# A change to a kernel

A Trainium2 kernel in Tile for eight cores. Each change is traced through the code before it is run; then its result is given, and at the end why.

## The inputs

From the reference program:

~~~python
D_MODEL = 1024
BATCH = 1
SEQ = 1024
DEPTH = 1
CHUNK = 64
EPS = 1e-6
DN_HEADS = 4
DN_DK = 128
DN_DV = 128
DN_QK_W = DN_HEADS * DN_DK
DN_V_W = DN_HEADS * DN_DV
DN_QKV_W = 2 * DN_QK_W + DN_V_W
CONV_WIDTH = 4
SWA_Q_HEADS = 8
SWA_KV_HEADS = 2
SWA_HEAD_DIM = 64
SWA_Q_W = SWA_Q_HEADS * SWA_HEAD_DIM
SWA_KV_W = SWA_KV_HEADS * SWA_HEAD_DIM
SWA_WINDOW = 128
SWA_WINDOW_CHUNKS = SWA_WINDOW // CHUNK
PEER_HEADS = 8
PEER_N_KEYS = 128
PEER_N_EXPERTS = PEER_N_KEYS * PEER_N_KEYS
PEER_D_KEY = 256
PEER_D_HALF = PEER_D_KEY // 2
PEER_TOPK = 16
PEER_TOKEN_BLOCK = 128
IN_SIZES = (DN_QKV_W, DN_HEADS, DN_HEADS, DN_V_W, SWA_Q_W, SWA_KV_W, SWA_KV_W, D_MODEL, D_MODEL)
IN_WIDTH = sum(IN_SIZES)
kernel_name = 'hybrid_deltanet_swa_peer_block'
_drawn_inputs = setup_float32
def setup_float32(seed: int = 0) -> dict:
    key = jax.random.key(0)
    ks = jax.random.split(key, 24)
    f32 = jnp.float32
    L = DEPTH
    D = D_MODEL
    def nrm(k, shape, scale):
        return jax.random.normal(k, shape, f32) * scale
    dt = jnp.exp(jax.random.uniform(ks[8], (L, DN_HEADS), f32, math.log(1e-3), math.log(1e-1)))
    return {
        'x': nrm(ks[0], (BATCH, SEQ, D), 1.0),
        'c': nrm(ks[1], (BATCH, D), 1.0),
        'ada_w': nrm(ks[2], (L, D, 6 * D), 0.5 * D ** -0.5),
        'ada_b': nrm(ks[3], (L, 6 * D), 0.02),
        'norm1_gain': 1.0 + nrm(ks[4], (L, D), 0.02),
        'w_in': nrm(ks[5], (L, D, IN_WIDTH), D ** -0.5),
        'conv_w': nrm(ks[6], (L, DN_QKV_W, CONV_WIDTH), CONV_WIDTH ** -0.5),
        'dn_a_log': jnp.log(jax.random.uniform(ks[7], (L, DN_HEADS), f32, 1.0, 16.0)),
        'dn_dt_bias': dt + jnp.log(-jnp.expm1(-dt)),
        'dn_out_gain': 1.0 + nrm(ks[9], (L, DN_DV), 0.02),
        'swa_sinks': nrm(ks[10], (L, SWA_Q_HEADS), 1.0),
        'w_dn_up': nrm(ks[11], (L, DN_V_W, D), DN_V_W ** -0.5),
        'w_swa_up': nrm(ks[12], (L, SWA_Q_W, D), SWA_Q_W ** -0.5),
        'w_out': nrm(ks[13], (L, D, D), D ** -0.5),
        'norm2_gain': 1.0 + nrm(ks[14], (L, D), 0.02),
        'peer_w_q': nrm(ks[15], (L, D, PEER_HEADS * PEER_D_KEY), D ** -0.5),
        'peer_sub_keys': nrm(ks[16], (L, PEER_HEADS, 2, PEER_N_KEYS, PEER_D_HALF), PEER_D_HALF ** -0.5),
        'peer_u': nrm(ks[17], (L, PEER_N_EXPERTS, D), D ** -0.5),
        'peer_v': nrm(ks[18], (L, PEER_N_EXPERTS, D), PEER_HEADS ** -0.5),
        'final_gain': 1.0 + nrm(ks[19], (D,), 0.02),
    }
def setup_float32(seed=0):
    import zlib
    import numpy as np
    out = dict(_drawn_inputs(seed))
    spreads = {}
    factors = {'ada_b': 3.793,
     'norm1_gain': 8.0,
     'dn_out_gain': 8.0,
     'swa_sinks': 8.0,
     'norm2_gain': 51.134,
     'final_gain': 7.845}
    for name, (base, spread) in spreads.items():
        noise = np.random.default_rng([zlib.crc32(name.encode()), seed]).standard_normal(out[name].shape)
        drawn = base * np.exp(spread * noise) if base else spread * noise
        out[name] = __import__('jax').numpy.asarray(drawn.astype(out[name].dtype))
    for name, factor in factors.items():
        out[name] = (out[name] * factor).astype(out[name].dtype)
    return out
def setup_inputs():
    return {k: jnp.asarray(v).astype(jnp.bfloat16) for k, v in setup_float32(0).items()}
~~~

## The kernel

This version passes the check below. Parts that the changes do not touch are left out, as marked.

~~~python
from contextlib import ExitStack
import ml_dtypes
import numpy as np
import concourse.bass as bass
from concourse import mybir
F32, BF, F16 = mybir.dt.float32, mybir.dt.bfloat16, mybir.dt.float16
I32, U32, U16 = mybir.dt.int32, mybir.dt.uint32, mybir.dt.uint16
ACT = mybir.ActivationFunctionType
ALU = mybir.AluOpType
AX = mybir.AxisListType.X
GROUPS = [list(range(8))]
ALL8 = ("core_a", "core_b", "hbm")
EPS = 1e-6
def input_shard_spec():
    return {
        "ada_w": (None, None, ALL8),
        "ada_b": (None, ALL8),
        "peer_u": (None, ALL8, None),
        "peer_v": (None, ALL8, None),
    }
def _consts():
    p = np.arange(128)[:, None]
# ... lines 23 to 39 left out
    flags[0, :, 1] = 1.0
    return cbf, cf16, cf32, flags
def kernel(tc, ins, outs):
    nc = tc.nc
    out = outs[0]
    pid = nc.partition_id()
    half = pid // 4
    head = pid % 4
    mm = nc.tensor.matmul
    act = nc.scalar.activation
    V = nc.vector
    G = nc.gpsimd
    with ExitStack() as top:
        cp = top.enter_context(tc.tile_pool(name="cp", bufs=1))
        psp = top.enter_context(tc.tile_pool(name="psp", bufs=8, space=bass.MemoryType.PSUM))
        def bank(shape, dt=F32):
            n = int(np.prod(shape[1:]))
            t = psp.tile([128, 2048 // mybir.dt.size(dt)], dt, tag="bank", name="bank")
            ap = t[:, 0:n]
            if len(shape) == 3:
                ap = ap.rearrange("p (a b) -> p a b", a=shape[1])
            return ap
        ncopy = [0]
        def evac(o, i):
            ncopy[0] += 1
            if ncopy[0] % 2:
                V.tensor_copy(o, i)
            else:
                nc.scalar.copy(o, i)
        a_cbf, a_cf16, a_cf32, a_fl = _consts()
        cbf = cp.tile([128, 640], BF, name="cbf")
        cf16 = cp.tile([128, 512], F16, name="cf16")
        cf32 = cp.tile([128, 384], F32, name="cf32")
        flg = cp.tile([128, 2], F32, name="flg")
        vec = cp.tile([32, 128], BF, name="vec")
        p1 = ExitStack()
        pa = p1.enter_context(tc.tile_pool(name="pa", bufs=1))
        pz = p1.enter_context(tc.tile_pool(name="pz", bufs=2))
        pw = p1.enter_context(tc.tile_pool(name="pw", bufs=4))
        pfx = ExitStack()
        pf = pfx.enter_context(tc.tile_pool(name="pf", bufs=1))
        pex = ExitStack()
        pe = pex.enter_context(tc.tile_pool(name="pe", bufs=1, side="right"))
        ada = pe.tile([128, 8, 768], BF, name="ada")
# ... lines 84 to 95 left out
        id16, maskd, masko, iota = (cf16[:, i * 128:(i + 1) * 128] for i in range(4))
        id32, triu, ones32 = (cf32[:, i * 128:(i + 1) * 128] for i in range(3))
        mhalf = cp.tile([128, 8], F32, name="mhalf")
        G.memset(mhalf[:], -0.5)
        xh = pe.tile([128, 5, 1024], BF, name="xh")
# ... lines 101 to 105 left out
        wqkv = pf.tile([128, 8, 384], BF, name="wqkv")
        for ct in range(3):
            nc.sync.dma_start(wqkv[:, :, ct * 128:(ct + 1) * 128], win[:, :, bass.ds(ct * 512 + head * 128, 128)])
        wab = pf.tile([128, 8, 8], BF, name="wab")
        nc.scalar.dma_start(wab[:], win[:, :, 1536:1544])
        cw = pa.tile([128, 3, 4], BF, name="cw")
        for ct in range(3):
            nc.scalar.dma_start(cw[:, ct, :], ins["conv_w"][0][bass.ds(ct * 512 + head * 128, 128), :])
        adt = pa.tile([128, 8], BF, name="adt")
        nc.scalar.dma_start(adt[:, 0:4], ins["dn_a_log"][0, :].partition_broadcast(128))
        nc.scalar.dma_start(adt[:, 4:8], ins["dn_dt_bias"][0, :].partition_broadcast(128))
        snk = pa.tile([128, 8], BF, name="snk")
        nc.scalar.dma_start(snk[:], ins["swa_sinks"][0, :].partition_broadcast(128))
        gdn128 = pa.tile([128, 128], BF, name="gdn128")
        nc.scalar.dma_start(gdn128[:], ins["dn_out_gain"][0, :].partition_broadcast(128))
        xown = cp.tile([128, 1024], BF, name="xown")
        nc.scalar.dma_start(xown[:], xin[bass.ds(pid * 128, 128), :])
        fgb = cp.tile([128, 1024], BF, name="fgb")
        nc.scalar.dma_start(fgb[:], ins["final_gain"][:].partition_broadcast(128))
        def wblock(c0, n):
            t = pw.tile([128, 4096], BF, tag="wblk", name="wblk")
            v = t[:, 0:8 * n].rearrange("p (a b) -> p a b", a=8)
            nc.sync.dma_start(v, win[:, :, c0:c0 + n])
            return v
        pvec = bank([128, 30], BF)
        nc.tensor.transpose(pvec, vec[0:30, :], id_bf[0:30, 0:30])
        vT = cp.tile([128, 30], F32, name="vT")
        V.tensor_copy(vT[:], pvec)
        sc = pa.tile([128, 8], F16, name="sc")
# ... lines 135 to 139 left out
        modo = cp.tile([128, 6], F32, name="modo")
        V.tensor_tensor(modo[:], pmod, vT[:, 24:30], ALU.add)
        modr = cp.tile([128, 8, 6], F32, name="modr")
        def allgather(dst, src, pat):
            with tc.collective(replica_groups=GROUPS, shared_outs=[dst], sems=1) as cc:
                (recv,) = cc.sems
                inc = cc.remote_dma_broadcast_einops(dst, src, remote_sem=recv, repeat=pat)
                cc.wait_inc(recv, inc, acquire=[dst])
        def alltoall(dst, src, pat):
            with tc.collective(replica_groups=GROUPS, shared_outs=[dst], sems=1) as cc:
                (recv,) = cc.sems
                inc = cc.remote_dma_broadcast_einops(dst, src, remote_sem=recv, rearrange=pat)
                cc.wait_inc(recv, inc, acquire=[dst])
        allgather(modr[:], modo[:], "R p f -> S p R f")
        mod = modr[:].rearrange("p a b -> p (a b)")
        gs1 = cp.tile([128, 8], F32, name="gs1")
        V.scalar_tensor_tensor(gs1[:], mod[:, 8:16], 1.0, vT[:, 8:16], ALU.add, ALU.mult)
        gs2 = cp.tile([128, 8], F32, name="gs2")
        V.scalar_tensor_tensor(gs2[:], mod[:, 32:40], 1.0, vT[:, 16:24], ALU.add, ALU.mult)
        hT = pf.tile([128, 8, 576], F16, name="hT")
        ptb = [bank([128, 2, 512], F16) for _ in range(4)]
        pth = bank([128, 8, 64], F16)
        ssq = pa.tile([128, 5], F32, name="ssq")
        rs = pa.tile([128, 5], F32, name="rs")
        for i in range(5):
            n = 64 if i == 0 else 128
            xi = xh[0:n, i, :]
            junk = pe.tile([128, 1024], BF, tag="junk", name="junk", bufs=2)
# ... lines 168 to 173 left out
            xn = pe.tile([128, 1024], F16, tag="xn", name="xn", bufs=2)
# ... lines 175 to 180 left out
        for k in range(8):
            if k % 2:
                act(hT[:, k, 64:576], ptb[k // 2][:, k % 2, :], ACT.Identity, bias=mod[:, k:k + 1], scale=gs1[:, k:k + 1])
                act(hT[:, k, 0:64], pth[:, k, :], ACT.Identity, bias=mod[:, k:k + 1], scale=gs1[:, k:k + 1])
            else:
                V.tensor_scalar(hT[:, k, 64:576], ptb[k // 2][:, k % 2, :], gs1[:, k:k + 1], mod[:, k:k + 1], ALU.mult, ALU.add)
                V.tensor_scalar(hT[:, k, 0:64], pth[:, k, :], gs1[:, k:k + 1], mod[:, k:k + 1], ALU.mult, ALU.add)
        hO = pa.tile([128, 8, 192], F16, name="hO")
        G.tensor_copy(hO[:], hT[:, :, bass.ds(head * 128, 192)])
        diag = pf.tile([128, 12, 128], BF, name="diag")
        for ct in range(3):
            for j in range(4):
                G.tensor_scalar(diag[:, ct * 4 + j, :], id_bf, cw[:, ct, j:j + 1], None, ALU.mult)
        pab = bank([128, 4, 8])
        for c in range(4):
            for k in range(8):
                mm(pab[:, c, :], hT[:, k, 64 + c * 128:192 + c * 128], wab[:, k, :], start=k == 0, stop=k == 7)
        abs_ = pa.tile([128, 4, 8], F32, name="abs_")
        V.tensor_copy(abs_[:], pab)
        av = pa.tile([128, 4], F32, name="av")
        bv = pa.tile([128, 4], F32, name="bv")
        hd = pa.tile([128, 2], F32, name="hd")
# ... lines 203 to 206 left out
        beta = pa.tile([128, 4], F32, name="beta")
        nbeta = pa.tile([128, 4], F32, name="nbeta")
# ... lines 209 to 213 left out
        for ct in range(3):
# ... lines 215 to 219 left out
            pre = pf.tile([128, 516], F16, name=f"pre{ct}")
            V.tensor_scalar(pre[:, 0:3], phalo[:, ct, 0:3], flg[:, 0:1], None, ALU.mult)
            evac(pre[:, 3:515], pp)
            pc = bank([128, 512])
            for j in range(4):
                mm(pc, diag[:, ct * 4 + j, :], pre[:, j:j + 512], start=j == 0, stop=j == 3)
            y = pf.tile([128, 512], F16, name=f"yT{ct}")
            act(y[:], pc, ACT.Silu)
            yT.append(y)
        sp1 = pa.tile([128, 4], F32, name="sp1")
        sp2 = pa.tile([128, 4], F32, name="sp2")
        ld = pa.tile([128, 4], F32, name="ld")
        V.tensor_scalar(av[:], av[:], hd[:, 1:2], None, ALU.add)
        V.scalar_tensor_tensor(sp1[:], av[:], -1.0, av[:], ALU.mult, ALU.min)
        act(sp1[:], sp1[:], ACT.Exp)
        act(sp2[:], sp1[:], ACT.Ln, bias=1.0)
        V.scalar_tensor_tensor(sp2[:], av[:], 0.0, sp2[:], ALU.max, ALU.add)
        ea = pa.tile([128, 1], F32, name="ea")
        act(ea[:], hd[:, 0:1], ACT.Exp)
        V.tensor_scalar(ld[:], sp2[:], ea[:, 0:1], -1.0, ALU.mult, ALU.mult)
        onesbf = cp.tile([128, 128], BF, name="onesbf")
        G.memset(onesbf[:], 1.0)
        epst = cp.tile([128, 2], F32, name="epst")
# ... lines 243 to 245 left out
        for ct in range(2):
            sq = pf.tile([128, 512], BF, name=f"sq{ct}")
# ... lines 248 to 250 left out
            lr = pf.tile([128, 512], F32, name=f"lr{ct}")
            act(lr[:], pq, ACT.Ln, bias=epst[:, 0:1])
            if ct == 0:
                act(lr[:], lr[:], ACT.Exp, scale=-0.5, bias=epst[:, 1:2])
            else:
                act(lr[:], lr[:], ACT.Exp, scale=-0.5)
            n = pa.tile([128, 512], F16, name=f"nT{ct}")
            V.tensor_tensor(n[:], yT[ct][:], lr[:], ALU.mult)
            nT.append(n)
        qT, kT = nT
        vTt = yT[2]
        pkn = bank([128, 4, 128], F16)
        pvn = bank([128, 4, 128], F16)
        for c in range(4):
            nc.tensor.transpose(pkn[:, c, :], kT[:, c * 128:(c + 1) * 128], id16)
            nc.tensor.transpose(pvn[:, c, :], vTt[:, c * 128:(c + 1) * 128], id16)
        kN = pa.tile([128, 4, 128], F16, name="kN")
        vN = pa.tile([128, 4, 128], F16, name="vN")
# ... lines 269 to 273 left out
        gg = pa.tile([128, 16], F32, name="gg")
        V.tensor_scalar(gg[:, 0:4], pg[:, 0:4], -1.0, None, ALU.mult)
        V.tensor_tensor(gg[:, 4:8], pg[:, 4:8], gg[:, 0:4], ALU.add)
        eg = pa.tile([128, 12], F32, name="eg")
# ... lines 278 to 286 left out
        eG = pa.tile([128, 512], F32, name="eG")
        act(eG[:], pgb.rearrange("p a b -> p (a b)"), ACT.Exp)
        gam = pa.tile([128, 4, 128], F32, name="gam")
        for c in range(4):
            act(gam[:, c, :], pgm[:, c, :], ACT.Exp, bias=gg[:, c:c + 1])
        qdT = pa.tile([128, 512], F16, name="qdT")
        V.tensor_tensor(qdT[:], qT[:], eG[:], ALU.mult)
        ke = pa.tile([128, 4, 128], F16, name="ke")
        kd = pa.tile([128, 4, 128], F16, name="kd")
# ... lines 296 to 304 left out
        tz = pa.tile([128, 4, 128], F16, name="tz")
        for c in range(4):
            V.scalar_tensor_tensor(tz[:, c, :], pgr[:, c, :], nbeta[:, c:c + 1], gam[:, c, :], ALU.mult, ALU.mult)
        aT = pa.tile([128, 4, 128], F16, name="aT")
        V.tensor_tensor(aT[:], pqk, gam[:], ALU.mult)
        def ztile(tag):
            return pz.tile([128, 4, 128], F16, tag=tag, name=tag, bufs=1 if tag in ("zo", "Pt", "Wt", "TT") else 2)
        def bc4(m):
            return m.unsqueeze(1).to_broadcast([128, 4, 128])
        z, zo = ztile("z"), ztile("zo")
        V.tensor_tensor(z[:], tz[:], bc4(maskd), ALU.mult)
        G.tensor_tensor(zo[:], tz[:], bc4(masko), ALU.mult)
        P = ztile("P")
        G.tensor_tensor(P[:], z[:], bc4(id16), ALU.add)
        def transp4(src, tag):
            pt = bank([128, 4, 128], F16)
            for c in range(4):
                nc.tensor.transpose(pt[:, c, :], src[:, c, :], id16)
            t = ztile(tag)
            evac(t[:], pt)
            return t
        def mul4(pairs, tag):
            pt = bank([128, 4, 128])
            for c in range(4):
                for i, (a, b) in enumerate(pairs):
                    mm(pt[:, c, :], a if a is id16 else a[:, c, :], b[:, c, :], start=i == 0, stop=i == len(pairs) - 1)
            t = ztile(tag)
            evac(t[:], pt)
            return t
        zt = transp4(z, "zt")
        for lvl in range(5):
# ... lines 336 to 339 left out
            P = mul4([(id16, P), (zt, P)], "P")
        Pt = transp4(P, "Pt")
        Wt = mul4([(zo, Pt)], "Wt")
        TT = mul4([(id16, P), (Wt, P)], "TT")
# ... lines 344 to 348 left out
        u2 = pa.tile([128, 4, 256], F32, name="u2")
# ... lines 350 to 352 left out
        wT = pa.tile([128, 4, 128], F16, name="wT")
        nc.scalar.copy(wT[:], pwt)
        st32 = pz.tile([128, 256], F32, tag="st32", name="st32")
        st16 = pz.tile([128, 256], F16, tag="st16", name="st16")
# ... lines 357 to 359 left out
        ol = pa.tile([128, 4, 128], F32, name="ol")
        rT = pa.tile([128, 4, 128], F16, name="rT")
        for c in range(4):
# ... lines 363 to 365 left out
            vn = pz.tile([128, 256], F16, tag="vn", name="vn")
# ... lines 367 to 374 left out
            n16 = pz.tile([128, 256], F16, tag="st16", name="st16")
            V.scalar_tensor_tensor(n16[:], st32[:], eg[:, 4 + c:5 + c], ps2, ALU.mult, ALU.add)
            if c < 3:
                n32 = pz.tile([128, 256], F32, tag="st32", name="st32")
                V.scalar_tensor_tensor(n32[:], st32[:], eg[:, 4 + c:5 + c], ps2, ALU.mult, ALU.add)
                st32 = n32
            st16 = n16
            nc.scalar.copy(ol[:, c, :], po[:, 0:128])
            nc.scalar.copy(rT[:, c, :], po[:, 128:256])
        sall = pa.tile([128, 8, 128], F16, name="sall")
        allgather(sall[:], st16[:, 0:128], "R p f -> S p R f")
        sin = pa.tile([128, 128], F16, name="sin")
        V.tensor_scalar(sin[:].unsqueeze(1), sall[:, bass.ds(head, 1), :], flg[:, 0:1], None, ALU.mult)
        osend = pa.tile([128, 8, 128], F16, name="osend")
        G.memset(osend[:], 0.0)
        pof = bank([128, 4, 128])
        for c in range(4):
            mm(pof[:, c, :], rT[:, c, :], sin[:], start=True, stop=True)
        V.tensor_tensor(osend[:, bass.ds(half * 4, 4), :], pof, ol[:], ALU.add)
        orcv = pa.tile([128, 8, 128], F16, name="orcv")
        alltoall(orcv[:], osend[:], "R p S f -> S p R f")
        pex.close()
        pfx.close()
        pr_ = top.enter_context(tc.tile_pool(name="pr_", bufs=1, side="right", reuse_waits="tile"))
        UT = pr_.tile([128, 16, 8, 128], BF, tag="UT", name="UT")
        pl = p1.enter_context(tc.tile_pool(name="pl", bufs=1, reuse_waits="tile"))
# ... lines 401 to 406 left out
        sqT = pl.tile([128, 4, 128], F16, name="sqT")
# ... lines 408 to 413 left out
        skT = pl.tile([128, 2, 2, 192], F16, name="skT")
# ... lines 415 to 422 left out
        sv = pl.tile([128, 2, 128], F16, name="sv")
# ... lines 424 to 426 left out
        smask = pl.tile([128, 192], BF, name="smask")
        V.scalar_tensor_tensor(smask[:], swh, flg[:, 1:2], swm, ALU.mult, ALU.add)
        nmx = pl.tile([128, 8], F32, name="nmx")
        den = pl.tile([128, 8], F32, name="den")
        snf = pl.tile([128, 8], F32, name="snf")
# ... lines 432 to 441 left out
        ngm = pl.tile([128, 8], F32, name="ngm")
        V.tensor_scalar(ngm[:], nmx[:], -1.0, None, ALU.mult)
        pr = pl.tile([128, 8, 192], F16, name="pr")
# ... lines 445 to 448 left out
        es = pl.tile([128, 8], F32, name="es")
# ... lines 450 to 453 left out
        prT = pl.tile([128, 8, 2, 128], F16, name="prT")
        G.memset(prT[64:128, :, 1, :], 0.0)
        for hb in range(2):
            pt0 = bank([128, 4, 128], F16)
            pt1 = bank([128, 4, 128], F16)
            for h in range(4):
                nc.tensor.transpose(pt0[:, h, :], pr[:, hb * 4 + h, 0:128], id16)
                nc.tensor.transpose(pt1[0:64, h, :], pr[:, hb * 4 + h, 128:192], id16)
            evac(prT[:, hb * 4:hb * 4 + 4, 0, :], pt0)
            evac(prT[0:64, hb * 4:hb * 4 + 4, 1, :], pt1[0:64])
        pos = bank([128, 8, 64])
        for h in range(8):
            kv = slice((h // 4) * 64, (h // 4 + 1) * 64)
            mm(pos[:, h, :], prT[:, h, 0, :], sv[:, 0, kv], start=True, stop=False)
            mm(pos[:, h, :], prT[:, h, 1, :], sv[:, 1, kv], start=False, stop=True)
        osw = pl.tile([128, 8, 64], F16, name="osw")
        V.tensor_tensor(osw[:], pos, den[:].unsqueeze(2).to_broadcast([128, 8, 64]), ALU.mult)
        oswT = pl.tile([128, 4, 128], F16, name="oswT")
        pt = bank([128, 4, 128], F16)
        oswf = osw[:].rearrange("p a b -> p (a b)")
        for i in range(4):
            nc.tensor.transpose(pt[:, i, :], oswf[:, i * 128:(i + 1) * 128], id16)
        evac(oswT[:], pt)
        def tok_proj(c0):
            w = wblock(c0, 512)
            p = bank([128, 512])
            for k in range(8):
                mm(p, hO[:, k, 64:192], w[:, k, :], start=k == 0, stop=k == 7)
            return p
        pzz = tok_proj(1544)
        zth = pl.tile([128, 512], F32, name="zth")
        gz = pl.tile([128, 4, 128], F32, name="gz")
# ... lines 486 to 489 left out
        sgd = pl.tile([128, 1024], F32, name="sgd")
        sgs = pl.tile([128, 1024], F32, name="sgs")
# ... lines 492 to 496 left out
        def wstream(src, shape):
            t = pw.tile([128, 4096], BF, tag="wblk", name="wst")
            v = t[:].rearrange("p (a b) -> p a b", a=shape[0])
            nc.sync.dma_start(v, src)
            return v
        wsu = wstream(ins["w_swa_up"][0].rearrange("(k p) c -> p k c", p=128), (4, 1024))
        for n in range(2):
# ... lines 504 to 507 left out
        g1b = pl.tile([128, 1024], F32, name="g1b")
        g2b = cp.tile([128, 1024], F32, name="g2b")
        for (dst, base) in ((g1b, 16), (g2b, 40)):
            for n in range(2):
                p = bank([128, 4, 128])
                for i in range(4):
                    mm(p[:, i, :], mod[:, base + n * 4 + i:base + n * 4 + i + 1].to_broadcast([128, 128]), id32, start=True, stop=True)
                evac(dst[:, n * 512:(n + 1) * 512], p.rearrange("p a b -> p (a b)"))
        sk = pl.tile([128, 16, 128], BF, name="sk")
        nc.sync.dma_start(sk[:], ins["peer_sub_keys"][0].rearrange("h p n d -> n (h p) d"))
        sbT = pl.tile([128, 16, 128], BF, name="sbT")
        for i in range(2):
# ... lines 520 to 535 left out
        osq = pl.tile([128, 4, 128], F32, name="osq")
        V.tensor_tensor(osq[:], oh, oh, ALU.mult)
        oss = pl.tile([128, 4], F32, name="oss")
# ... lines 539 to 542 left out
        og = pl.tile([128, 4, 128], F16, name="og")
        V.tensor_tensor(og[:], osq[:], oss[:].unsqueeze(2).to_broadcast([128, 4, 128]), ALU.mult)
        ogT = pl.tile([128, 4, 128], F16, name="ogT")
        pt = bank([128, 4, 128], F16)
# ... lines 547 to 549 left out
        mg = pl.tile([128, 1024], F16, name="mg")
        mgT = pl.tile([128, 8, 128], F16, name="mgT")
        for n in range(2):
# ... lines 553 to 556 left out
            V.tensor_tensor(sgd[:, s], p, sgd[:, s], ALU.mult)
            V.tensor_tensor(mg[:, s], sgd[:, s], sgs[:, s], ALU.add)
            pt = bank([128, 4, 128], F16)
            for i in range(4):
                nc.tensor.transpose(pt[:, i, :], mg[:, n * 512 + i * 128:n * 512 + (i + 1) * 128], id16)
            evac(mgT[:, n * 4:n * 4 + 4, :], pt)
        x1 = cp.tile([128, 1024], F32, name="x1")
        xss = cp.tile([128, 4], F32, name="xss")
        for n in range(2):
            s = slice(n * 512, (n + 1) * 512)
            p = bank([128, 512])
            for k in range(8):
                mm(p, mgT[:, k, :], wou[n][:, k, :], start=k == 0, stop=k == 7)
            V.tensor_tensor(x1[:, s], p, g1b[:, s], ALU.mult)
            V.tensor_tensor(x1[:, s], x1[:, s], xown[:, s], ALU.add)
            act(sgd[:, s], x1[:, s], ACT.Square, accum_out=xss[:, n:n + 1])
        V.tensor_tensor(xss[:, 2:3], xss[:, 0:1], xss[:, 1:2], ALU.add)
        V.tensor_scalar(xss[:, 2:3], xss[:, 2:3], 1.0 / 1024, EPS, ALU.mult, ALU.add)
        G.tensor_tensor(xss[:, 3:4], xss[:, 2:3], mhalf[:, 0:1], ALU.pow)
        h2n = pl.tile([128, 1024], F16, name="h2n")
        V.tensor_scalar(h2n[:], x1[:], xss[:, 3:4], None, ALU.mult)
        h2T = cp.tile([128, 8, 128], F16, name="h2T")
        for n in range(2):
            pt = bank([128, 4, 128], F16)
            for i in range(4):
                k = n * 4 + i
                nc.tensor.transpose(pt[:, i, :], h2n[:, k * 128:(k + 1) * 128], id16)
            for i in range(4):
                k = n * 4 + i
                if i % 2:
                    act(h2T[:, k, :], pt[:, i, :], ACT.Identity, bias=mod[:, 24 + k:25 + k], scale=gs2[:, k:k + 1])
                else:
                    V.tensor_scalar(h2T[:, k, :], pt[:, i, :], gs2[:, k:k + 1], mod[:, 24 + k:25 + k], ALU.mult, ALU.add)
        h2A = cp.tile([128, 8, 1024], F16, name="h2A")
        allgather(h2A[:], h2T[:].rearrange("p a b -> p (a b)"), "R p f -> S p R f")
        scs = cp.tile([128, 16, 128], F32, name="scs")
        wqv = ins["peer_w_q"][0].rearrange("(k p) c -> p k c", p=128)
        for b in range(4):
            wq = wstream(wqv[:, :, b * 512:(b + 1) * 512], (8, 512))
            p = bank([128, 4, 128])
            for i in range(4):
                for k in range(8):
                    mm(p[:, i, :], wq[:, k, i * 128:(i + 1) * 128], h2T[:, k, :], start=k == 0, stop=k == 7)
            qp = pl.tile([128, 4, 128], F16, tag="qp", name="qp", bufs=2)
            evac(qp[:], p)
            p2 = bank([128, 4, 128])
            for i in range(4):
                mm(p2[:, i, :], qp[:, i, :], sbT[:, b * 4 + i, :], start=True, stop=True)
            nc.scalar.copy(scs[:, b * 4:b * 4 + 4, :], p2)
        p1.close()
        p2x = top.enter_context(tc.tile_pool(name="p2x", bufs=1, reuse_waits="tile"))
        p2b = top.enter_context(tc.tile_pool(name="p2b", bufs=2, reuse_waits="tile"))
        vsrc = ins["peer_v"][0].rearrange("(m p) d -> p m d", p=128)
        Vw0 = p2x.tile([128, 16, 512], BF, name="Vw0")
        for i in range(2):
            nc.sync.dma_start(Vw0[:, 8 * i:8 * i + 8, :], vsrc[:, 8 * i:8 * i + 8, 0:512])
        svl = p2x.tile([128, 16, 16], F32, name="svl")
        six = p2x.tile([128, 16, 16], U32, name="six")
        for r in range(16):
            V.max(svl[:, r, 0:8], scs[:, r, :])
            tmp = p2b.tile([128, 128], F32, tag="tmp", name="tmp")
            V.match_replace(tmp[:], svl[:, r, 0:8], scs[:, r, :], -3.0e38)
            V.max(svl[:, r, 8:16], tmp[:])
            V.max_index(six[:, r, 0:8], svl[:, r, 0:8], scs[:, r, :])
            V.max_index(six[:, r, 8:16], svl[:, r, 8:16], scs[:, r, :])
        sif = p2x.tile([128, 16, 16], F32, name="sif")
        V.tensor_copy(sif[:], six[:])
        sv4 = svl[:].rearrange("p (h s) k -> p h s k", s=2)
        si4 = sif[:].rearrange("p (h s) k -> p h s k", s=2)
        i1s = p2x.tile([128, 8, 16], F32, name="i1s")
        V.tensor_scalar(i1s[:], si4[:, :, 0, :], 128.0, 512.0, ALU.mult, ALU.add)
        NC_ = 50
        cand = p2x.tile([128, 8, NC_], F32, name="cand")
        code = p2x.tile([128, 8, NC_], F32, name="code")
# ... lines 631 to 638 left out
        cv = p2x.tile([128, 8, 16], F32, name="cv")
        for h in range(8):
            V.max(cv[:, h, 0:8], cand[:, h, :])
            tmp2 = p2b.tile([128, NC_], F32, tag="tmp2", name="tmp2")
            V.match_replace(tmp2[:], cv[:, h, 0:8], cand[:, h, :], -3.0e38)
            V.max(cv[:, h, 8:16], tmp2[:])
        m_bc = cv[:, :, 0:1].to_broadcast([128, 8, NC_])
        t_bc = cv[:, :, 15:16].to_broadcast([128, 8, NC_])
        e16 = p2x.tile([128, 8, 16], F32, name="e16")
        V.tensor_tensor(e16[:], cv[:], cv[:, :, 0:1].to_broadcast([128, 8, 16]), ALU.subtract)
        act(e16[:], e16[:], ACT.Exp)
        zs = p2x.tile([128, 8], F32, name="zs")
        V.tensor_reduce(zs[:], e16[:], AX, ALU.add)
        V.reciprocal(zs[:], zs[:])
        ec = p2x.tile([128, 8, NC_], F32, name="ec")
        V.tensor_tensor(ec[:], cand[:], m_bc, ALU.subtract)
        act(ec[:], ec[:], ACT.Exp)
        w16 = p2x.tile([128, 8, NC_], F16, name="w16")
        V.tensor_tensor(w16[:], ec[:], zs[:].unsqueeze(2).to_broadcast([128, 8, NC_]), ALU.mult)
        msk = p2x.tile([128, 8, NC_], F32, name="msk")
        V.tensor_tensor(msk[:], cand[:], t_bc, ALU.is_ge)
        ci = p2x.tile([128, 8, NC_], I32, name="ci")
        wi = p2x.tile([128, 8, NC_], I32, name="wi")
        V.tensor_copy(ci[:], code[:])
        V.tensor_copy(wi[:], w16[:].bitcast(U16))
        V.tensor_scalar(ci[:], ci[:], 15, None, ALU.logical_shift_left)
        V.tensor_tensor(ci[:], ci[:], wi[:], ALU.bitwise_or)
        key = p2x.tile([128, 8, NC_], F32, name="key")
        V.tensor_tensor(key[:], ci[:].bitcast(F32), msk[:], ALU.mult)
        ks = p2x.tile([128, 8, 16], F32, name="ks")
        for h in range(8):
            V.max(ks[:, h, 0:8], key[:, h, :])
            tmp2 = p2b.tile([128, NC_], F32, tag="tmp2", name="tmp2")
# ... lines 672 to 674 left out
        ti = p2x.tile([128, 3, 128], I32, name="ti")
        V.tensor_scalar(ti[:, 0, :], ki, 22, 255, ALU.logical_shift_right, ALU.bitwise_and)
        V.tensor_scalar(ti[:, 1, :], ki, 15, 127, ALU.logical_shift_right, ALU.bitwise_and)
        V.tensor_scalar(ti[:, 2, :], ki, 32767, None, ALU.bitwise_and)
        tf = p2x.tile([128, 3, 128], F16, name="tf")
        V.tensor_scalar(tf[:, 0, :], ti[:, 0, :], -4.0, None, ALU.add)
        V.tensor_copy(tf[:, 1, :], ti[:, 1, :])
        V.tensor_copy(tf[:, 2, :].bitcast(U16), ti[:, 2, :])
        ptf = bank([128, 3, 128], F16)
        for i in range(3):
            nc.tensor.transpose(ptf[:, i, :], tf[:, i, :], id16)
        tT = p2x.tile([128, 3, 128], F32, name="tT")
        V.tensor_copy(tT[:], ptf)
        gr = [p2x.tile([128, 2, 8, 512], F16, tag=f"gr{i}", name=f"gr{i}") for i in range(2)]
        TB = 8
        for tb in range(128 // TB):
            o1 = p2b.tile([128, TB, 128], F16, tag="o1", name="o1")
            o2 = p2b.tile([128, TB, 128], F16, tag="o2", name="o2")
            for t in range(TB):
                tt = tb * TB + t
                V.tensor_scalar(o1[:, t, :], iota, tT[:, 0, tt:tt + 1], None, ALU.is_equal)
                V.tensor_scalar(o2[:, t, :], iota, tT[:, 1, tt:tt + 1], tT[:, 2, tt:tt + 1], ALU.is_equal, ALU.mult)
            if tb % 4 == 0:
                gsend = p2b.tile([128, 128, 32], F16, tag="gsend", name="gsend")
            for q in range(TB // 4):
                p = bank([128, 4, 128])
                for t in range(4):
                    mm(p[:, t, :], o2[:, q * 4 + t, :], o1[:, q * 4 + t, :], start=True, stop=True)
                t0 = (tb * TB + q * 4) % 32
                evac(gsend[:, :, t0:t0 + 4].rearrange("p i t -> p t i"), p)
            if tb % 4 == 3:
                qq = tb // 4
                alltoall(gr[qq // 2][:, qq % 2, :, :], gsend[:].rearrange("p i t -> p (i t)").rearrange("p (s f) -> p s f", s=8), "R p S f -> S p R f")
        actT = p2x.tile([128, 16, 1024], F16, name="actT")
        h2v = h2A[:].rearrange("p r (k t) -> p k r t", k=8)
        for m in range(16):
            for n in range(2):
                p = bank([128, 512])
                for k in range(8):
                    mm(p, UT[:, m, k, :], h2v[:, k, 4 * n:4 * n + 4, :], start=k == 0, stop=k == 7)
                act(actT[:, m, n * 512:(n + 1) * 512], p, ACT.Gelu)
        av4 = actT[:].rearrange("p m (r t) -> p m r t", r=8)
        for qq in range(4):
            gv = gr[qq // 2][:, qq % 2, :, :].rearrange("p r (m t) -> p m r t", m=16)
            for m in range(16):
                a = av4[:, m, :, qq * 32:(qq + 1) * 32]
                V.tensor_tensor(a, a, gv[:, m, :, :], ALU.mult)
        Vw1 = pr_.tile([128, 16, 512], BF, tag="UT", name="Vw1")
        for i in range(2):
            nc.sync.dma_start(Vw1[:, 8 * i:8 * i + 8, :], vsrc[:, 8 * i:8 * i + 8, 512:1024])
        prec = p2x.tile([128, 2, 8, 512], F16, tag="gr0", name="prec")
        x2 = p2x.tile([128, 1024], F32, name="x2")
        fss = p2x.tile([128, 4], F32, name="fss")
        for n in range(2):
            s = slice(n * 512, (n + 1) * 512)
            part = p2b.tile([128, 8, 512], F16, tag="gsend", name="part")
            for j in range(8):
                p = bank([128, 512])
                for m in range(16):
                    mm(p, actT[:, m, j * 128:(j + 1) * 128], (Vw1 if n else Vw0)[:, m, :], start=m == 0, stop=m == 15)
                evac(part[:, j, :], p)
            alltoall(prec[:, n, :, :], part[:], "R p S f -> S p R f")
            p = bank([128, 512])
            for j in range(8):
                mm(p, id16, prec[:, n, j, :], start=j == 0, stop=j == 7)
            V.tensor_tensor(x2[:, s], p, g2b[:, s], ALU.mult)
            V.tensor_tensor(x2[:, s], x2[:, s], x1[:, s], ALU.add)
            jk = p2b.tile([128, 512], F32, tag="o1", name="jk")
            act(jk[:], x2[:, s], ACT.Square, accum_out=fss[:, n:n + 1])
        V.tensor_tensor(fss[:, 2:3], fss[:, 0:1], fss[:, 1:2], ALU.add)
        V.tensor_scalar(fss[:, 2:3], fss[:, 2:3], 1.0 / 1024, EPS, ALU.mult, ALU.add)
        G.tensor_tensor(fss[:, 3:4], fss[:, 2:3], mhalf[:, 0:1], ALU.pow)
        yo = p2x.tile([128, 1024], BF, name="yo")
        V.scalar_tensor_tensor(yo[:], x2[:], fss[:, 3:4], fgb[:], ALU.mult, ALU.mult)
        yall = p2x.tile([128, 8, 1024], BF, tag="gr1", name="yall")
        allgather(yall[:], yo[:], "R p f -> S p R f")
        nc.sync.dma_start(out[0].rearrange("(r p) d -> p r d", p=128), yall[:])
~~~

## The check

Each version is built for the chip and then run in the instruction-level simulator with its race detector on. The run must end, and the outputs must be finite and agree with the reference within bounds. A version can fail by a data race, a semaphore race, a deadlock, NaN or inf, wrong values, a read of memory that it has not written, or a refusal by the build. The simulator fills memory that was never written with NaN and refuses most reads of bytes that still belong to an earlier tile. Tile gives a tile its slot at its first write; tiles of one tag take their slots in the order in which the code first writes them, while other ready work may be reordered; a deadlock over slots is found when the kernel is built.

## Change 1, to the kernel above

~~~diff
--- before.py
+++ after.py
@@ -1,3 +1,10 @@
+_DUMPS=[]
+def _mkdump(nc):
+    def dump(name, ap):
+        t=nc.dram_tensor("dmp_"+name, list(ap.shape), ap.dtype)
+        nc.sync.dma_start(t[tuple(slice(None) for _ in ap.shape)], ap)
+        _DUMPS.append("dmp_"+name)
+    return dump
 from contextlib import ExitStack
 import ml_dtypes
 import numpy as np
@@ -41,6 +48,7 @@
     return cbf, cf16, cf32, flags
 def kernel(tc, ins, outs):
     nc = tc.nc
+    dump=_mkdump(nc)
     out = outs[0]
     pid = nc.partition_id()
     half = pid // 4
@@ -187,6 +195,7 @@
                 V.tensor_scalar(hT[:, k, 0:64], pth[:, k, :], gs1[:, k:k + 1], mod[:, k:k + 1], ALU.mult, ALU.add)
         hO = pa.tile([128, 8, 192], F16, name="hO")
         G.tensor_copy(hO[:], hT[:, :, bass.ds(head * 128, 192)])
+        dump("hT", hT[:])
         diag = pf.tile([128, 12, 128], BF, name="diag")
         for ct in range(3):
             for j in range(4):
@@ -226,6 +235,7 @@
             y = pf.tile([128, 512], F16, name=f"yT{ct}")
             act(y[:], pc, ACT.Silu)
             yT.append(y)
+        dump("beta", beta[:])
         sp1 = pa.tile([128, 4], F32, name="sp1")
         sp2 = pa.tile([128, 4], F32, name="sp2")
         ld = pa.tile([128, 4], F32, name="ld")
@@ -258,6 +268,9 @@
             V.tensor_tensor(n[:], yT[ct][:], lr[:], ALU.mult)
             nT.append(n)
         qT, kT = nT
+        dump("qT", qT[:])
+        dump("kT", kT[:])
+        dump("ld", ld[:])
         vTt = yT[2]
         pkn = bank([128, 4, 128], F16)
         pvn = bank([128, 4, 128], F16)
@@ -381,6 +394,7 @@
             st16 = n16
             nc.scalar.copy(ol[:, c, :], po[:, 0:128])
             nc.scalar.copy(rT[:, c, :], po[:, 128:256])
+        dump("ol", ol[:])
         sall = pa.tile([128, 8, 128], F16, name="sall")
         allgather(sall[:], st16[:, 0:128], "R p f -> S p R f")
         sin = pa.tile([128, 128], F16, name="sin")
@@ -393,6 +407,7 @@
         V.tensor_tensor(osend[:, bass.ds(half * 4, 4), :], pof, ol[:], ALU.add)
         orcv = pa.tile([128, 8, 128], F16, name="orcv")
         alltoall(orcv[:], osend[:], "R p S f -> S p R f")
+        dump("orcv", orcv[:])
         pex.close()
         pfx.close()
         pr_ = top.enter_context(tc.tile_pool(name="pr_", bufs=1, side="right", reuse_waits="tile"))
@@ -468,6 +483,7 @@
             mm(pos[:, h, :], prT[:, h, 1, :], sv[:, 1, kv], start=False, stop=True)
         osw = pl.tile([128, 8, 64], F16, name="osw")
         V.tensor_tensor(osw[:], pos, den[:].unsqueeze(2).to_broadcast([128, 8, 64]), ALU.mult)
+        dump("osw", osw[:])
         oswT = pl.tile([128, 4, 128], F16, name="oswT")
         pt = bank([128, 4, 128], F16)
         oswf = osw[:].rearrange("p a b -> p (a b)")
@@ -506,8 +522,7 @@
                 mm(p, oswT[:, i, :], wsu[:, i, n * 512:(n + 1) * 512], start=i == 0, stop=i == 3)
             V.tensor_tensor(sgs[:, n * 512:(n + 1) * 512], p, sgs[:, n * 512:(n + 1) * 512], ALU.mult)
         g1b = pl.tile([128, 1024], F32, name="g1b")
-        g2b = cp.tile([128, 1024], F32, name="g2b")
-        for (dst, base) in ((g1b, 16), (g2b, 40)):
+        for (dst, base) in ((g1b, 16),):
             for n in range(2):
                 p = bank([128, 4, 128])
                 for i in range(4):
@@ -560,6 +575,7 @@
             for i in range(4):
                 nc.tensor.transpose(pt[:, i, :], mg[:, n * 512 + i * 128:n * 512 + (i + 1) * 128], id16)
             evac(mgT[:, n * 4:n * 4 + 4, :], pt)
+        dump("mg", mg[:])
         x1 = cp.tile([128, 1024], F32, name="x1")
         xss = cp.tile([128, 4], F32, name="xss")
         for n in range(2):
@@ -570,6 +586,7 @@
             V.tensor_tensor(x1[:, s], p, g1b[:, s], ALU.mult)
             V.tensor_tensor(x1[:, s], x1[:, s], xown[:, s], ALU.add)
             act(sgd[:, s], x1[:, s], ACT.Square, accum_out=xss[:, n:n + 1])
+        dump("x1", x1[:])
         V.tensor_tensor(xss[:, 2:3], xss[:, 0:1], xss[:, 1:2], ALU.add)
         V.tensor_scalar(xss[:, 2:3], xss[:, 2:3], 1.0 / 1024, EPS, ALU.mult, ALU.add)
         G.tensor_tensor(xss[:, 3:4], xss[:, 2:3], mhalf[:, 0:1], ALU.pow)
@@ -587,8 +604,11 @@
                     act(h2T[:, k, :], pt[:, i, :], ACT.Identity, bias=mod[:, 24 + k:25 + k], scale=gs2[:, k:k + 1])
                 else:
                     V.tensor_scalar(h2T[:, k, :], pt[:, i, :], gs2[:, k:k + 1], mod[:, 24 + k:25 + k], ALU.mult, ALU.add)
-        h2A = cp.tile([128, 8, 1024], F16, name="h2A")
+        dump("h2T", h2T[:])
+        h2A = cp.tile([128, 8, 1024], F16, tag="h2A", name="h2A")
         allgather(h2A[:], h2T[:].rearrange("p a b -> p (a b)"), "R p f -> S p R f")
+        ms = ExitStack()
+        ms.enter_context(tc.manual_schedule(engines={mybir.EngineType.PE, mybir.EngineType.DVE, mybir.EngineType.Activation}))
         scs = cp.tile([128, 16, 128], F32, name="scs")
         wqv = ins["peer_w_q"][0].rearrange("(k p) c -> p k c", p=128)
         for b in range(4):
@@ -598,11 +618,12 @@
                 for k in range(8):
                     mm(p[:, i, :], wq[:, k, i * 128:(i + 1) * 128], h2T[:, k, :], start=k == 0, stop=k == 7)
             qp = pl.tile([128, 4, 128], F16, tag="qp", name="qp", bufs=2)
-            evac(qp[:], p)
+            nc.scalar.copy(qp[:], p)
             p2 = bank([128, 4, 128])
             for i in range(4):
                 mm(p2[:, i, :], qp[:, i, :], sbT[:, b * 4 + i, :], start=True, stop=True)
             nc.scalar.copy(scs[:, b * 4:b * 4 + 4, :], p2)
+        dump("scs", scs[:])
         p1.close()
         p2x = top.enter_context(tc.tile_pool(name="p2x", bufs=1, reuse_waits="tile"))
         p2b = top.enter_context(tc.tile_pool(name="p2b", bufs=2, reuse_waits="tile"))
@@ -610,6 +631,17 @@
         Vw0 = p2x.tile([128, 16, 512], BF, name="Vw0")
         for i in range(2):
             nc.sync.dma_start(Vw0[:, 8 * i:8 * i + 8, :], vsrc[:, 8 * i:8 * i + 8, 0:512])
+        actT = p2x.tile([128, 16, 1024], F16, name="actT")
+        h2v = h2A[:].rearrange("p r (k t) -> p k r t", k=8)
+        sn = [0]
+        def s_units(cnt):
+            for _ in range(cnt):
+                m, n = sn[0] // 2, sn[0] % 2
+                sn[0] += 1
+                p = bank([128, 512])
+                for k in range(8):
+                    mm(p, UT[:, m, k, :], h2v[:, k, 4 * n:4 * n + 4, :], start=k == 0, stop=k == 7)
+                act(actT[:, m, n * 512:(n + 1) * 512], p, ACT.Gelu)
         svl = p2x.tile([128, 16, 16], F32, name="svl")
         six = p2x.tile([128, 16, 16], U32, name="six")
         for r in range(16):
@@ -646,22 +678,23 @@
         t_bc = cv[:, :, 15:16].to_broadcast([128, 8, NC_])
         e16 = p2x.tile([128, 8, 16], F32, name="e16")
         V.tensor_tensor(e16[:], cv[:], cv[:, :, 0:1].to_broadcast([128, 8, 16]), ALU.subtract)
-        act(e16[:], e16[:], ACT.Exp)
-        zs = p2x.tile([128, 8], F32, name="zs")
-        V.tensor_reduce(zs[:], e16[:], AX, ALU.add)
-        V.reciprocal(zs[:], zs[:])
         ec = p2x.tile([128, 8, NC_], F32, name="ec")
         V.tensor_tensor(ec[:], cand[:], m_bc, ALU.subtract)
+        s_units(12)
+        act(e16[:], e16[:], ACT.Exp)
         act(ec[:], ec[:], ACT.Exp)
-        w16 = p2x.tile([128, 8, NC_], F16, name="w16")
-        V.tensor_tensor(w16[:], ec[:], zs[:].unsqueeze(2).to_broadcast([128, 8, NC_]), ALU.mult)
         msk = p2x.tile([128, 8, NC_], F32, name="msk")
         V.tensor_tensor(msk[:], cand[:], t_bc, ALU.is_ge)
         ci = p2x.tile([128, 8, NC_], I32, name="ci")
         wi = p2x.tile([128, 8, NC_], I32, name="wi")
         V.tensor_copy(ci[:], code[:])
+        V.tensor_scalar(ci[:], ci[:], 15, None, ALU.logical_shift_left)
+        zs = p2x.tile([128, 8], F32, name="zs")
+        V.tensor_reduce(zs[:], e16[:], AX, ALU.add)
+        V.reciprocal(zs[:], zs[:])
+        w16 = p2x.tile([128, 8, NC_], F16, name="w16")
+        V.tensor_tensor(w16[:], ec[:], zs[:].unsqueeze(2).to_broadcast([128, 8, NC_]), ALU.mult)
         V.tensor_copy(wi[:], w16[:].bitcast(U16))
-        V.tensor_scalar(ci[:], ci[:], 15, None, ALU.logical_shift_left)
         V.tensor_tensor(ci[:], ci[:], wi[:], ALU.bitwise_or)
         key = p2x.tile([128, 8, NC_], F32, name="key")
         V.tensor_tensor(key[:], ci[:].bitcast(F32), msk[:], ALU.mult)
@@ -680,72 +713,92 @@
         V.tensor_scalar(tf[:, 0, :], ti[:, 0, :], -4.0, None, ALU.add)
         V.tensor_copy(tf[:, 1, :], ti[:, 1, :])
         V.tensor_copy(tf[:, 2, :].bitcast(U16), ti[:, 2, :])
+        dump("tf", tf[:])
+        s_units(5)
         ptf = bank([128, 3, 128], F16)
         for i in range(3):
             nc.tensor.transpose(ptf[:, i, :], tf[:, i, :], id16)
         tT = p2x.tile([128, 3, 128], F32, name="tT")
         V.tensor_copy(tT[:], ptf)
-        gr = [p2x.tile([128, 2, 8, 512], F16, tag=f"gr{i}", name=f"gr{i}") for i in range(2)]
-        TB = 8
-        for tb in range(128 // TB):
-            o1 = p2b.tile([128, TB, 128], F16, tag="o1", name="o1")
-            o2 = p2b.tile([128, TB, 128], F16, tag="o2", name="o2")
-            for t in range(TB):
-                tt = tb * TB + t
+        gr = [p2x.tile([128, 8, 512], F16, tag=f"gr{i % 2}", name=f"gr{i}") for i in range(4)]
+        gn = [0]
+        gs_ = [None]
+        def g_group():
+            g = gn[0]
+            if g == 32:
+                return
+            gn[0] += 1
+            o1 = p2b.tile([128, 4, 128], F16, tag="o1", name="o1", bufs=4)
+            o2 = p2b.tile([128, 4, 128], F16, tag="o2", name="o2", bufs=4)
+            for t in range(4):
+                tt = g * 4 + t
                 V.tensor_scalar(o1[:, t, :], iota, tT[:, 0, tt:tt + 1], None, ALU.is_equal)
                 V.tensor_scalar(o2[:, t, :], iota, tT[:, 1, tt:tt + 1], tT[:, 2, tt:tt + 1], ALU.is_equal, ALU.mult)
-            if tb % 4 == 0:
-                gsend = p2b.tile([128, 128, 32], F16, tag="gsend", name="gsend")
-            for q in range(TB // 4):
-                p = bank([128, 4, 128])
-                for t in range(4):
-                    mm(p[:, t, :], o2[:, q * 4 + t, :], o1[:, q * 4 + t, :], start=True, stop=True)
-                t0 = (tb * TB + q * 4) % 32
-                evac(gsend[:, :, t0:t0 + 4].rearrange("p i t -> p t i"), p)
-            if tb % 4 == 3:
-                qq = tb // 4
-                alltoall(gr[qq // 2][:, qq % 2, :, :], gsend[:].rearrange("p i t -> p (i t)").rearrange("p (s f) -> p s f", s=8), "R p S f -> S p R f")
-        actT = p2x.tile([128, 16, 1024], F16, name="actT")
-        h2v = h2A[:].rearrange("p r (k t) -> p k r t", k=8)
-        for m in range(16):
-            for n in range(2):
-                p = bank([128, 512])
-                for k in range(8):
-                    mm(p, UT[:, m, k, :], h2v[:, k, 4 * n:4 * n + 4, :], start=k == 0, stop=k == 7)
-                act(actT[:, m, n * 512:(n + 1) * 512], p, ACT.Gelu)
+            if g % 8 == 0:
+                gs_[0] = p2b.tile([128, 128, 32], F16, tag="gsend", name="gsend")
+            gsend = gs_[0]
+            p = bank([128, 4, 128])
+            for t in range(4):
+                mm(p[:, t, :], o2[:, t, :], o1[:, t, :], start=True, stop=True)
+            t0 = (g * 4) % 32
+            nc.scalar.copy(gsend[:, :, t0:t0 + 4].rearrange("p i t -> p t i"), p)
+            if g % 8 == 7:
+                alltoall(gr[g // 8][:], gsend[:].rearrange("p i t -> p (i t)").rearrange("p (s f) -> p s f", s=8), "R p S f -> S p R f")
         av4 = actT[:].rearrange("p m (r t) -> p m r t", r=8)
-        for qq in range(4):
-            gv = gr[qq // 2][:, qq % 2, :, :].rearrange("p r (m t) -> p m r t", m=16)
+        def gate_mul(q):
+            gv = gr[q][:].rearrange("p r (m t) -> p m r t", m=16)
             for m in range(16):
-                a = av4[:, m, :, qq * 32:(qq + 1) * 32]
+                a = av4[:, m, :, q * 32:(q + 1) * 32]
                 V.tensor_tensor(a, a, gv[:, m, :, :], ALU.mult)
+        for g in range(15):
+            s_units(1)
+            g_group()
+            if g == 13:
+                gate_mul(0)
         Vw1 = pr_.tile([128, 16, 512], BF, tag="UT", name="Vw1")
         for i in range(2):
             nc.sync.dma_start(Vw1[:, 8 * i:8 * i + 8, :], vsrc[:, 8 * i:8 * i + 8, 512:1024])
-        prec = p2x.tile([128, 2, 8, 512], F16, tag="gr0", name="prec")
         x2 = p2x.tile([128, 1024], F32, name="x2")
         fss = p2x.tile([128, 4], F32, name="fss")
-        for n in range(2):
-            s = slice(n * 512, (n + 1) * 512)
-            part = p2b.tile([128, 8, 512], F16, tag="gsend", name="part")
+        yo = p2x.tile([128, 1024], BF, name="yo")
+        yall = cp.tile([128, 8, 1024], BF, tag="h2A", name="yall")
+        outv = out[0].rearrange("(r p) d -> p r d", p=128)
+        prec = {}
+        def finish_q(q):
+            P_ = slice(q * 32, (q + 1) * 32)
+            p = bank([128, 8, 32])
+            for r in range(8):
+                mm(p.rearrange("p a b -> p (a b)"), id16, prec[q][:, r, :], start=r == 0, stop=r == 7)
+            yg = p2b.tile([128, 8, 32], F32, tag="yg", name="yg")
+            V.tensor_tensor(yg[:], p, mod[:, 40:48].unsqueeze(2).to_broadcast([128, 8, 32]), ALU.mult)
+            for n in range(2):
+                s = slice(n * 512, (n + 1) * 512)
+                pt = bank([128, 4, 128])
+                for i in range(4):
+                    nc.tensor.transpose(pt[P_, i, :], yg[:, n * 4 + i, :], id32)
+                V.tensor_tensor(x2[P_, s], pt[P_].rearrange("p a b -> p (a b)"), x1[P_, s], ALU.add)
+                jk = p2b.tile([128, 512], BF, tag="jk", name="jk")
+                act(jk[P_, :], x2[P_, s], ACT.Square, accum_out=fss[P_, n:n + 1])
+            V.tensor_tensor(fss[P_, 2:3], fss[P_, 0:1], fss[P_, 1:2], ALU.add)
+            V.tensor_scalar(fss[P_, 2:3], fss[P_, 2:3], 1.0 / 1024, EPS, ALU.mult, ALU.add)
+            G.tensor_tensor(fss[P_, 3:4], fss[P_, 2:3], mhalf[P_, 0:1], ALU.pow)
+            V.scalar_tensor_tensor(yo[P_, :], x2[P_, :], fss[P_, 3:4], fgb[P_, :], ALU.mult, ALU.mult)
+            allgather(yall[P_, :, :], yo[P_, :], "R p f -> S p R f")
+            nc.sync.dma_start(outv[P_], yall[P_, :, :])
+        for q in range(4):
+            part = p2b.tile([128, 8, 8, 32], F16, tag="part", name="part")
             for j in range(8):
-                p = bank([128, 512])
+                g_group()
+                p = bank([128, 8, 32])
+                vw = Vw0 if j < 4 else Vw1
                 for m in range(16):
-                    mm(p, actT[:, m, j * 128:(j + 1) * 128], (Vw1 if n else Vw0)[:, m, :], start=m == 0, stop=m == 15)
-                evac(part[:, j, :], p)
-            alltoall(prec[:, n, :, :], part[:], "R p S f -> S p R f")
-            p = bank([128, 512])
-            for j in range(8):
-                mm(p, id16, prec[:, n, j, :], start=j == 0, stop=j == 7)
-            V.tensor_tensor(x2[:, s], p, g2b[:, s], ALU.mult)
-            V.tensor_tensor(x2[:, s], x2[:, s], x1[:, s], ALU.add)
-            jk = p2b.tile([128, 512], F32, tag="o1", name="jk")
-            act(jk[:], x2[:, s], ACT.Square, accum_out=fss[:, n:n + 1])
-        V.tensor_tensor(fss[:, 2:3], fss[:, 0:1], fss[:, 1:2], ALU.add)
-        V.tensor_scalar(fss[:, 2:3], fss[:, 2:3], 1.0 / 1024, EPS, ALU.mult, ALU.add)
-        G.tensor_tensor(fss[:, 3:4], fss[:, 2:3], mhalf[:, 0:1], ALU.pow)
-        yo = p2x.tile([128, 1024], BF, name="yo")
-        V.scalar_tensor_tensor(yo[:], x2[:], fss[:, 3:4], fgb[:], ALU.mult, ALU.mult)
-        yall = p2x.tile([128, 8, 1024], BF, tag="gr1", name="yall")
-        allgather(yall[:], yo[:], "R p f -> S p R f")
-        nc.sync.dma_start(out[0].rearrange("(r p) d -> p r d", p=128), yall[:])
+                    mm(p, vw[:, m, (j % 4) * 128:(j % 4 + 1) * 128], av4[:, m, :, q * 32:(q + 1) * 32], start=m == 0, stop=m == 15)
+                nc.scalar.copy(part[:, :, j, :], p)
+                if j == 5 and q < 3:
+                    gate_mul(q + 1)
+                if j == 4 and q > 0:
+                    finish_q(q - 1)
+            prec[q] = p2b.tile([128, 8, 256], F16, tag="prec", name="prec")
+            alltoall(prec[q][:], part[:].rearrange("p s j t -> p s (j t)"), "R p S f -> S p R f")
+        finish_q(3)
+        ms.close()
~~~

### Trace

1. The diff, hunk by hunk.
   - `_mkdump` and the `dump(...)` calls: new DRAM tensors, written from SBUF by `nc.sync.dma_start`.
   - `g2b` removed; the `g1b` loop runs once.
   - `h2A` gets `tag="h2A"`; `manual_schedule` opens on PE, DVE and Activation.
   - `evac(qp[:], p)` becomes `nc.scalar.copy`.
   - `actT`, `h2v` and the counter-driven `s_units` move ahead of the top-k.
   - Softmax lines reordered; `s_units(12)` added before the Exps, `s_units(5)` before `ptf`.
   - `gr` becomes four [128,8,512] tiles over tags gr0 and gr1; `g_group` handles four tokens; `gate_mul(q)` handles 32 tokens per rank.
   - A 15-trip loop of `s_units(1)`, `g_group()`, with `gate_mul(0)` at `g == 13`.
   - The last product becomes feature-major per quarter (`part`, `prec`, `finish_q`); `yall` uses tag h2A in `cp`.

2. Dumps. Each reads a tile after its writer in code order, and Tile tracks that dependency. Sources are SBUF tiles (`hT`, `beta`, `qT`, `scs`, `tf` and others), never PSUM, so the DMA route is legal. `dump("scs", scs[:])` follows the fourth copy, so all 16 rows are written. `beta`'s writers are among lines left out, but the passing kernel already reads the tile. Closed.

3. Removal of `g2b`. Its only printed reader was `V.tensor_tensor(x2[:, s], p, g2b[:, s], ALU.mult)`, which is gone. Its replacement, `mod[:, 40:48]`, holds one gain per feature: partition is feature, column is block of 128. `finish_q` multiplies `p[feature, j, t]` by column j, which is the right axis.

4. Softmax reorder. `e16` is written by the subtract, then Exp on ACT, then `zs`, its reciprocal, then `w16` from `ec` and `zs`. `wi` reads `w16` after its write. `ci` is shifted before `wi` is or-ed in, and `wi` was never shifted before either. Same arithmetic, so nothing arises here.

5. Count of `s_units`. Unit u computes `m, n = sn[0] // 2, sn[0] % 2` and writes `actT[:, m, n * 512:(n + 1) * 512]`. All of `actT` needs units 0 to 31.
   - `s_units(12)`: units 0 to 11, so m = 0 to 5.
   - `s_units(5)`: units 12 to 16, ending at m = 8, n = 0.
   - Loop g = 0: unit 17 (m = 8, n = 1). g = 7: unit 24. g = 13: unit 30 (m = 15, n = 0). g = 14: unit 31 (m = 15, n = 1).
   The total is 12 + 5 + 15 = 32, so the whole tile is eventually written. The order against the gate multiply still has to be checked.

6. `gate_mul(0)` at g = 13. Question: is every byte it reads written by then? It runs `for m in range(16)` on `a = av4[:, m, :, q * 32:(q + 1) * 32]`, all eight r. At m = 15 that covers columns r*128 to r*128+31 for r = 0 to 7, that is 0–31, 128–159, and on to 896–927. Columns 512 and above of m = 15 belong to unit 31. The loop body is
   `s_units(1)`, `g_group()`, `if g == 13: gate_mul(0)`.
   After g = 13 the counter is 17 + 14 = 31, so units 0 to 30 are done and unit 31 is not. It is issued in the next trip. `V.tensor_tensor(a, a, gv[:, m, :, :], ALU.mult)` at m = 15 therefore reads `actT[:, 15, 512:544]`, 640–671, 768–799 and 896–927 with no writer before it.

7. Could another writer or a reordering save it? `actT` is written only by the Gelu in `s_units` and by `gate_mul`. `s_units` is a new name, so any call to it would be an added line of the diff; there are only those three call sites. Tile draws dependencies from trace order: the later Gelu must wait for the earlier read (a WAR/WAW edge), not the reverse. DVE and ACT are also on the manual schedule. The read comes first on every schedule.

8. What lies in those bytes? `p1.close()` precedes `p2x`, so its space comes from what `pa`, `pz`, `pw` and `pl` freed. `actT` is 16 × 1024 × 2 = 32 KiB per partition. The bytes of unit 31 hold either data of an earlier tile, which the simulator refuses to read, or the NaN fill. Were the read allowed, unit 31's Gelu would overwrite the product and leave those tokens ungated at m = 15, giving finite wrong values at the end. The refused or unwritten read comes earlier.

9. Remaining places: `gr` and `gsend`. `gr[0]` is filled at g = 7, before `gate_mul(0)`. Groups 15 to 22 run in q = 0, 23 to 30 in q = 1, and 31 at q = 2, j = 0. `gr[1]` (g = 15) arrives at q = 0, j = 0 and is read at j = 5. `gr[2]` (g = 23) arrives at q = 1, j = 0, and reuses gr0 after `gate_mul(0)`. `gr[3]` (g = 31) arrives at q = 2, j = 0, and reuses gr1 after `gate_mul(1)` at q = 0, j = 5. First writes and last reads of each tag fall in code order, with no slot cycle.

10. `Vw1` under tag UT. Its first write comes after the last UT reader (unit 31, g = 14) in code order. `yall` under h2A is first written in `finish_q(0)`, after the last read of `h2v`. Both sizes match.

11. Last product and `finish_q`. `p` has 8 × 32 = 256 fp32 columns, within a bank. `part[:, :, j, :]` has order s, j, t, and prec's 256 columns are (j t), so the sum over r with `id16` lands as [feature, j, t]. Transposes go to partitions 32q, a legal column-tile start (0/32/64/96), as the Trainium skill's TensorE page gives. The DVE operands of the quarter lines all start at partition 32q, so their SBUF inputs share a quadrant. `prec[q-1]` is read at j = 4 of q, with two buffers. These close.

12. Slots and order at build. All `bank` first writes are on PE. Readers on ACT and DVE wait only for earlier PE work, and `finish_q` goes PE, DVE, PE with no return to a later instruction. No cycle appears in the printed lines.

13. Space. Removed: `g2b` 4 KiB, and `gr` shrinks from 32 to 16 KiB. Added: `prec` 8, `part` 8, `jk` 2, `yg` 2 KiB. The net is 0 KiB, so a refusal for space is unlikely.

14. Weighing. The one fault found is certain on every schedule: `gate_mul(0)` sits one trip too early, and reads the half of `actT[:, 15]` that unit 31 writes only in trip 14. The build should accept the kernel, and the simulator is expected to stop at that VectorE read. NaN or wrong values are the fallback if the read were let through.

Verdict before the run: it reads memory that it has not written, or goes out of bounds (chance of passing: 3 in 100).

### Result

The version read memory that it had not written, or went out of bounds.

~~~text
concourse.bass_interp.WorkerFailure: Worker process crashed during simulation: 1 (exit code 1), 3 (exit code 1), 4 (exit code 1), 5 (exit code 1), 6 (exit code 1), 7 (exit code 1), 8 (exit code 1)
Worker 1 raised RuntimeError: Attempt to read data for sbuf tensor actT_1647 (id: 177) accessed memory that's potentially conflicting with
- wst_1504 (line 514, id: 170)
(The other workers' errors are in this exception's `raised`, and on stderr.)
~~~

## Trying a fix

Step 6 found it: the refused read of actT_1647 (id 177) is `gate_mul(0)` reading unit 31's part of row 15. Those bytes still belong to wst_1504 (id 170, line 514), a `wstream` tile. The multiply must follow unit 31, hence trip 14.

~~~diff
--- before.py
+++ after.py
@@ -754,5 +754,5 @@
             s_units(1)
             g_group()
-            if g == 13:
+            if g == 14:
                 gate_mul(0)
         Vw1 = pr_.tile([128, 16, 512], BF, tag="UT", name="Vw1")
~~~

In trip 14 `s_units(1)` issues unit 31 first, so all 32 units have written `actT` before the multiply. `gr[0]` is filled at g = 7, and its slot is reused only by `gr[2]` at g = 23, after the multiply. No space or count changes. The remaining risk is a fault that the early stop hid, in `finish_q`, its partial-partition allgathers or the reuse of tag h2A; steps 9 to 11 found none there. Chance of passing: 87 in 100.

The patched version was refused by the build.

~~~text
(Matmult: I-3222)Source Kernel "test_kernel:timed_kernel"File "kernel.py",line 778 [INTERNAL_ERROR] [NCC_IBIR151] PSUM partition on transpose matrix multiplication outputs must be 0, got partition 32 instead! - Please open a support ticket at https:/issues/new. You may also be able to obtain more information using the 'XLA_IR_DEBUG' and 'XLA_HLO_DEBUG' environment variables.
~~~

### A second try, on top of the first

The first fault is gone from the code: in trip 14 `s_units(1)` issues unit 31 before the multiply. Another fault that it hid now shows, a refusal by the compiler back end, NCC_IBIR151 on Matmult I-3222, line 778. This fp32 transpose's PSUM output must start at partition 0, and it got 32. In `finish_q(q)`, `P_` starts at q * 32, so the added line `nc.tensor.transpose(pt[P_, i, :], yg[:, n * 4 + i, :], id32)` starts at 32, 64 and 96 for q = 1, 2 and 3. The other printed transposes write from partition 0. Step 11 took the column-tile starts, which hold for a matmul, as enough for a transpose. This repair puts the 32 token rows at partition 32q without transpose mode. An ordinary matmul with `yg` stationary and `id32` moving gives `yg.T @ id32`, the same [32, 128] block, and leaves the `x2`, `x1` and `fss` operands on the same partitions.

~~~diff
--- before.py
+++ after.py
@@ -776,5 +776,5 @@
                 pt = bank([128, 4, 128])
                 for i in range(4):
-                    nc.tensor.transpose(pt[P_, i, :], yg[:, n * 4 + i, :], id32)
+                    mm(pt[P_, i, :], yg[:, n * 4 + i, :], id32, start=True, stop=True)
                 V.tensor_tensor(x2[P_, s], pt[P_].rearrange("p a b -> p (a b)"), x1[P_, s], ALU.add)
                 jk = p2b.tile([128, 512], BF, tag="jk", name="jk")
~~~

The matmul contracts 128 features, gives 32 rows and 128 fp32 columns in one bank, and starts at 0, 32, 64 or 96, the column-tile starts. The kernel already multiplies by `id32` in fp32 for `g1b`. Each column block is a group of one matmul, so cleared bits lose nothing. No space or slot order changes. The remaining risk is a further refusal by the back end, over the partial-partition gathers or the start at 96. Chance of passing: 82 in 100.

The patched version passed the check.

The run confirms that both faults are gone from the patched version, which was not run on a chip. The patch cures them. `gate_mul(0)` now follows unit 31's Gelu on ScalarE, which it needs, and also stands behind group 14's compares in VectorE's order, which it does not need. The fp32 matmul by `id32` replaces transpose mode; the check bounds its error but does not show it bit-equal. No other printed place needs mending.

## Why change 1 failed

The first deciding rule: tracked dependencies follow code order, so a read placed before its only writer meets an earlier tile's bytes or the NaN fill, and the simulator, by the check's statement, refuses most reads of an earlier tile's bytes. In the kernel before the change, the gate loop stood after all 32 products and their Gelu writes. The message does not name the instruction, but `gate_mul(0)` is the only printed reader of `actT` before unit 31.

The second rule comes from the build's message: an fp32 matmul in transpose mode, as here, must write PSUM from partition 0, whereas an ordinary fp32 matmul may start at a column tile, as the Trainium skill's page on TensorE gives it. Before the change no printed transpose wrote elsewhere, and the last product was not transposed at all.

A chip would be harmed by the first fault too: unit 31's Gelu would overwrite the early product, and those 4 × 32 tokens would stay ungated at m = 15 (not run). The second would never reach a chip, since the build refuses it.

The trace in hindsight. Steps 5 to 7 decided the first fault: the 32-unit count, the position of `gate_mul(0)` and the lack of any other writer. Step 8 left open whether the bytes were an earlier tile's or the NaN fill; the first message settles it for an earlier tile.

Step 11 is where the second fault was missed: "a legal column-tile start" is true of a matmul, but not enough for a transpose. Step 14 is false in "The build should accept the kernel": the same transposes stood in the failing version, and the back end refused them once the read was mended.

Step 10 is false in "Both sizes match": `UT` is 32 KiB per partition and `Vw1` 16 KiB, which merely fits its slot; only `yall` and `h2A` are equal, at 16 KiB.

Step 12 is false in "Readers on ACT and DVE wait only for earlier PE work": `nc.scalar.copy(part[:, :, j, :], p)` at q = 2 also waits for q = 0's `alltoall` to release a `part` slot.

Step 2's words on who writes `beta` rest on left-out lines. The patched version passed with the same tiles and slots, which settles the doubts over space and slots in steps 12 and 13.

To carry over. When a loop that fills a tile piece by piece is interleaved with a consumer of that tile, count the pieces issued before the consumer's exact trip and compare the columns of the pieces still missing with the columns that it reads. When a transpose's output is moved off partition 0, check the rule for transposes, not only the one for matmuls.
